# A change to a kernel

A Trainium2 kernel in raw Bass. Each change is traced through the code before it is run; then its result is given, and at the end why.

## The inputs

From the reference program:

~~~python
D_MODEL = 1024
BATCH = 1
SEQ = 2048
DEPTH = 1
GDN_HEAD_DIM = 128
GDN_WIDTH = D_MODEL // 2
GDN_HEADS = GDN_WIDTH // GDN_HEAD_DIM
GDN_CONV = 4
CHUNK = 64
SC_WIDTH = D_MODEL - GDN_WIDTH
SC_GROUPS = 8
SC_CONV = 3
MIX_WIDTH = GDN_WIDTH + SC_WIDTH
IN_COLS = 4 * GDN_WIDTH + 2 * GDN_HEADS + 3 * SC_WIDTH
N_MEM = 256
XATTN_HEADS = 4
XATTN_HEAD_DIM = D_MODEL // XATTN_HEADS
D_FF = ((8 * D_MODEL + 3 * 256 - 1) // (3 * 256)) * 256
EPS = 1e-6
kernel_name = "hybrid_gdn_shortconv_memxattn_block"
_drawn_inputs = setup_inputs
def setup_inputs(seed: int = 0) -> dict:
    key = jax.random.key(seed)
    ks = jax.random.split(key, 24)
    f32 = jnp.float32
    L = DEPTH
    def dense(k, fan_in, shape):
        return jax.random.normal(k, shape, f32) * (fan_in ** -0.5)
    def gain(k, n):
        return 1.0 + 0.02 * jax.random.normal(k, (L, n), f32)
    dt = jnp.exp(jax.random.uniform(ks[5], (L, GDN_HEADS), f32, np.log(1e-3), np.log(1e-1)))
    return {
        "x": jax.random.normal(ks[0], (BATCH, SEQ, D_MODEL), f32),
        "mem": jax.random.normal(ks[1], (BATCH, N_MEM, D_MODEL), f32),
        "norm_mix_g": gain(ks[2], D_MODEL),
        "w_in": dense(ks[3], D_MODEL, (L, D_MODEL, IN_COLS)),
        "conv_qkv_w": dense(ks[4], GDN_CONV, (L, GDN_CONV, 3 * GDN_WIDTH)),
        "a_log": jnp.log(jax.random.uniform(ks[6], (L, GDN_HEADS), f32, 1.0, 16.0)),
        "dt_bias": dt + jnp.log(-jnp.expm1(-dt)),
        "gdn_norm_g": gain(ks[7], GDN_HEAD_DIM),
        "conv_sc_w": dense(ks[8], SC_CONV, (L, SC_CONV, SC_WIDTH)),
        "sc_norm_g": gain(ks[9], SC_WIDTH),
        "w_out": dense(ks[10], MIX_WIDTH, (L, MIX_WIDTH, D_MODEL)),
        "norm_x_g": gain(ks[11], D_MODEL),
        "norm_mem_g": gain(ks[12], D_MODEL),
        "w_xq": dense(ks[13], D_MODEL, (L, D_MODEL, D_MODEL)),
        "w_xk": dense(ks[14], D_MODEL, (L, D_MODEL, D_MODEL)),
        "w_xv": dense(ks[15], D_MODEL, (L, D_MODEL, D_MODEL)),
        "w_xo": dense(ks[16], D_MODEL, (L, D_MODEL, D_MODEL)),
        "norm_ffn_g": gain(ks[17], D_MODEL),
        "w_gate": dense(ks[18], D_MODEL, (L, D_MODEL, D_FF)),
        "w_up": dense(ks[19], D_MODEL, (L, D_MODEL, D_FF)),
        "w_down": dense(ks[20], D_FF, (L, D_FF, D_MODEL)),
        "norm_final_g": 1.0 + 0.02 * jax.random.normal(ks[21], (D_MODEL,), f32),
    }
def setup_inputs(seed=0):
    import zlib
    import numpy as np
    out = dict(_drawn_inputs(seed))
    spreads = {}
    factors = {'gdn_norm_g': 7.845,
     'sc_norm_g': 4.825,
     'norm_x_g': 8.0,
     'norm_mem_g': 8.0,
     'norm_ffn_g': 4.748,
     'norm_final_g': 2.747}
    for name, (base, spread) in spreads.items():
        noise = np.random.default_rng([zlib.crc32(name.encode()), seed]).standard_normal(out[name].shape)
        drawn = base * np.exp(spread * noise) if base else spread * noise
        out[name] = __import__('jax').numpy.asarray(drawn.astype(out[name].dtype))
    for name, factor in factors.items():
        out[name] = (out[name] * factor).astype(out[name].dtype)
    return out
~~~

## The kernel

This version passes the check below. Parts that the changes do not touch are left out, as marked.

~~~python
import concourse.bass as bass
from concourse import mybir
from contextlib import ExitStack
f32 = mybir.dt.float32
f32r = mybir.dt.float32r
ACT = mybir.ActivationFunctionType
ALU = mybir.AluOpType
AX = mybir.AxisListType
P = 128
SEQ = 2048
D = 1024
KT = D // P
HALF = 1024
NHALF = SEQ // HALF
TT = HALF // P
# ... lines 16 to 77 left out
def block_kernel(nc, x, mem, w_units, w_ab, conv_w, sc_w, a_log, dt_bias, gdn_g, sc_g,
                 g_mix, g_mem, g_x, g_ffn, g_fin, out):
    ctx = ExitStack()
    with ctx:
# ... lines 82 to 229 left out
        PS = ctx.enter_context(nc.psum_tensor("PS", [P, 8, 512], f32))
# ... lines 231 to 236 left out
        S = {}
# ... lines 238 to 249 left out
        sems("gct_ready gc_stored ldg ld0 ld1 ldz0 ldz1 sq_ready sqh_ready sql_ready rln_ready rn_ready gu_ready diff_ready egb_ready relu_ready "
             "dec_ready decm_ready am0_ready am_ready kqn_ready qdec_ready kbg_ready "
             "kdec_ready vb_ready a_ready attn_ready x_ready xe_ready t_ready ym_ready wt_ready vnew_ready "
             "s_ready osq_ready ossum_ready ost_ready oln_ready oy_ready ostep on_ready oo_ready "
             "o_stored")
# ... lines 255 to 262 left out
        def bank(b, n=1):
# ... lines 264 to 530 left out
        def load_mix(act, half, kk):
            act.dma_start((mix_first if kk < 2 else mixraw)[:, kk % 2, :],
                          mix_d[(kk + KT // 2) % KT, :, bass.ds(half * HALF, HALF)])\
                .then_inc(S[f"mix_in{kk % 2}"], 16)
# ... lines 535 to 538 left out
        def squares(act, half, m, par, first=False):
# ... lines 540 to 586 left out
        def store_o(act, half, m):
            act.wait_ge(S["oo_ready"], half * TT + m + 1)
            act.dma_start(mix_d[0:NH, :, bass.ds(half * HALF + m * P, P)]
                          .rearrange("h p t -> p h t"), oo[:, :, :]).then_inc(S["o_stored"], 16)
# ... lines 591 to 593 left out
        def sc_rms(act, R, c, b=2):
# ... lines 595 to 810 left out
        def part_hi(act, half, j, s, k, first=False):
# ... lines 812 to 856 left out
        def gates_dve(dve, half, late):
# ... lines 858 to 883 left out
            dve.wait_ge(S["oo_ready"], half * TT)
# ... lines 885 to 901 left out
            step("sp", lambda: dve.scalar_tensor_tensor(flat(g["t3"]), flat(g["t0"]), 0.0,
                                                        flat(g["t3"]), ALU.max, ALU.add))
# ... lines 904 to 971 left out
        def output_o(dve, n, m, par):
            dve.wait_ge(S["ont_full"], n + 1)
            dve.wait_ge(S["o_stored"], n * 16)
            dve.wait_ge(S[f"ldz{par}"], (n - par) * 8 + 16)
            dve.scalar_tensor_tensor(hflat(oo[:, :, :]), bank(7), gdng[:, 0:1],
                                     hflat(zz[:, par, :, :]), ALU.mult, ALU.mult)\
                .then_inc(S["oo_ready"], 1)
# ... lines 979 to 1001 left out
        def sc_y_product(dve, R, c):
            dve.wait_ge(S[f"sc_step{c}"], R * 3 + 3)
            dve.wait_ge(S[f"sc_full{c}"], R * 3 + 3)
            dve.wait_ge(S["y_stored"], R * 32)
            dve.tensor_tensor(sc_y[:, c, :], sc_acc[:, c, :], bank(c), ALU.mult)\
                .then_inc(S[f"scy_ready{c}"], 1)
# ... lines 1008 to 1019 left out
        def chunk_dve(dve, half, m, par, j, first, last):
            n = half * TT + m
            R = half * 4 + j
            A = dec[par]
            gram = bank(5, 2).rearrange("p b (h s t) -> p b h s t", h=2, s=2)
            two = lambda t: t.rearrange("p (b h) t -> p b h t", b=2)
            for step in STEPS:
                l = int(step[1]) if step[0] in "yx" else 0
                if step == "gram":
                    if not first:
                        output_scale(dve, n - 1)
                    dve.wait_ge(S["gram_full"], n + 1)
                    dve.wait_ge(S["decm_ready"], n * 3 + 3)
                    dve.tensor_tensor(two(am0[:, :, :]), gram[:, :, :, 0, :], two(am0[:, :, :]),
                                      ALU.mult).then_inc(S["am0_ready"], 1)
                    dve.tensor_tensor(two(A[:, 0, :, :]), gram[:, :, :, 0, :], two(A[:, 0, :, :]),
                                      ALU.mult).then_inc(S["a_ready"], 1)
                if step == "a1t":
                    if first:
                        for c in range(2):
                            dve.wait_ge(S[f"st_stored{c}"], (half + 1) * NH * 4 * 16)
                    dve.wait_ge(S["vt_full"], n + 1)
                    dve.wait_ge(S["vn_full"], n)
                    dve.tensor_tensor(vb[:, :, :], r4(bank(3)), gate("beta", m), ALU.mult)\
                        .then_inc(S["vb_ready"], 1)
                    dve.wait_ge(S["a1t_full"], n + 1)
                    dve.tensor_tensor(Xm[:, :, :], over_heads(ident[:, :]), r4(bank(2)),
                                      ALU.subtract).then_inc(S["x_ready"], 1)
                    even_columns(dve, n, 1)
                    if not first:
                        outputs_scaled(dve, n - 1)
                    if par == 1:
                        sc_u_product(dve, R, 0)
                    elif not first:
                        sc_y_product(dve, R - 1, 1)
                if step == "y1":
                    dve.tensor_tensor(two(A[:, 1, :, :]), gram[:, :, :, 1, :], two(A[:, 1, :, :]),
                                      ALU.mult).then_inc(S["attn_ready"], 1)
                if step[0] == "x":
                    dve.wait_ge(S["xy_full"], n * 6 + l)
                    dve.wait_ge(S["x_ready"], n * LEVELS + l)
                    dve.tensor_tensor(
                        odd_blocks(Xm[:, :, :], l), odd_blocks(Xm[:, :, :], l),
                        bank(4)[:, 0:NH * P // 2].rearrange("p (m c) -> p m c", c=1 << l),
                        ALU.subtract).then_inc(S["x_ready"], 1)
                    if l < LEVELS - 1:
                        even_columns(dve, n, l + 1)
                if step == "x1":
                    dve.wait_ge(S["kt_full"], n + 1)
                    dve.wait_ge(S["w_full"], n)
                    dve.tensor_tensor(kbg[:, :, :], r4(bank(7)), gate("nbeg", m), ALU.mult)\
                        .then_inc(S["kbg_ready"], 1)
                    if par == 0 and not first:
                        sc_normalise(dve, R - 1, j - 1, 0)
                if step == "x2":
                    dve.wait_ge(S["kv_full"], n)
                    dve.tensor_tensor(kdec[:, :, :], r4(bank(7)), gate("fdec", m), ALU.mult)\
                        .then_inc(S["kdec_ready"], 1)
                    if par == 1:
                        sc_u_product(dve, R, 1)
                if step == "x3" and not first:
                    output_o(dve, n - 1, m - 1, 1 - par)
                if step == "x4":
                    if not last:
                        differences(dve, half, m + 1, 1 - par, False)
                    if par == 0 and not first:
                        sc_normalise(dve, R - 1, j - 1, 1)
                if par == 1 and step in ("x1", "x3", "x4"):
                    sc_tap(dve, R, j, 0, {"x1": 0, "x3": 1, "x4": 2}[step])
                if par == 1 and step == "x5":
                    sc_tap(dve, R, j, 1, 0)
                    sc_tap(dve, R, j, 1, 1)
                if par == 1 and step == "x6":
                    sc_tap(dve, R, j, 1, 2)
                    dve.tensor_copy(sc_halo[:, bass.ds(j, 1), :].rearrange("p n k -> p (n k)"),
                                    sc_u[:, HALF:HALF + 2]).then_inc(S["sc_halo_out"], 1)
                if par == 0 and step == "y6":
                    dve.wait_ge(S["sc_halo_out"], R)
                    dve.tensor_copy(sc_u[:, 0:2], sc_halo[:, bass.ds(j, 1), :]
                                    .rearrange("p n k -> p (n k)")).then_inc(S["sc_halo_in"], 1)
                if step == "x6" and par == 1:
# ... lines 1101 to 1106 stand in the diff
                        .then_inc(S["ossum_ready"], 1)
                    dve.wait_ge(S["ossum_ready"], n + 1)
                    dve.tensor_scalar(ost["t"][:, :], ost["ss"][:, :], 1.0 / HD, EPS, ALU.mult,
                                      ALU.add).then_inc(S["ost_ready"], 1)
                    dve.wait_ge(S["kv_full"], n + 1)
                    dve.wait_ge(S["s_ready"], n * 4)
                    for hh in range(NH):
                        dve.scalar_tensor_tensor(
                            state[:, hh, :], state[:, hh, :],
                            G["elast"][:, bass.ds(m, 1), hh:hh + 1].rearrange("p n h -> p (n h)"),
                            r4(bank(3))[:, hh, :], ALU.mult, ALU.add).then_inc(S["s_ready"], 1)
# ... lines 1118 to 1124 stand in the diff
            sc_normalise(dve, R, 3, 1)
            output_o(dve, n, TT - 1, 1)
        def prep_lo(dve, item):
            src, hi, lo = prep_halves(item)
            if item[0] == "p":
                i = int(item[1:])
                dve.wait_ge(S["pr_full"], PREP[item] + 1)
                dve.wait_ge(S[f"pr_stored{i % 4}"], i // 4 * 16)
                dve.tensor_copy(hi[:, CH:D], src[:, CH:D]).then_inc(S["pr_lo"], 1)
            else:
                dve.wait_ge(S["pr_hi"], PREP[item] + 1)
                dve.tensor_tensor(lo, src, hi.bitcast(f32), ALU.subtract).then_inc(S["pr_lo"], 1)
        def att_max(dve, half, hp, t):
            q = tile_no(half, hp, t)
            par = t % 2
            dve.wait_ge(S["s_full"], q + 1)
            if t >= 2:
                dve.wait_ge(S["p_exp"], q - 1)
            dve.tensor_reduce(smx[:, par, 2, :], bank(par).rearrange("p (e s) -> p e s", e=2),
                              AX.X, ALU.max).then_inc(S["mx_step"], 1)
            dve.wait_ge(S["mx_step"], q + 1)
            dve.tensor_scalar(smx[:, par, 0, :], smx[:, par, 2, :], -XD ** -0.5, None, ALU.mult)\
                .then_inc(S["mx_ready"], 1)
        def att_scale(dve, half, hp, t):
            q = tile_no(half, hp, t)
            par = t % 2
            dve.wait_ge(S["p_exp"], q + 1)
            dve.reciprocal(smx[:, par, 3, :], smx[:, par, 1, :]).then_inc(S["rs_ready"], 1)
            dve.wait_ge(S["rs_ready"], q + 1)
            dve.tensor_tensor(pp[:, par, :, :], pp[:, par, :, :],
                              smx[:, par, 3, :].unsqueeze(2).broadcast_to([P, 2, N_MEM]), ALU.mult)\
                .then_inc(S["p_ready"], 1)
        def att_pt_lo(dve, half, hp, t):
            dve.wait_ge(S["pt_hi"], tile_no(half, hp, t) + 1)
            dve.tensor_tensor(flat(pt_lo[:, t % 3, :, :]), bank(2 + t % 2),
                              flat(pt_hi[:, t % 3, :, :]).bitcast(f32), ALU.subtract)\
                .then_inc(S["pt_lo"], 1)
        def group_lo(dve, half, g):
            hi, lo = group_halves(g)
            dve.wait_ge(S["tr_hi"], group_tr_hi(half, g))
            dve.tensor_tensor(lo, group_out(g), hi.bitcast(f32), ALU.subtract)\
                .then_inc(S[f"tr_lo{g % 2}"], 1)
        def x_sum(dve, half, name):
            kind, p = name.split(".")[0], int(name.split(".")[1])
            def done(other):
                g = GROUPS.index((other, p))
                dve.wait_ge(S[f"tr_full{g % 2}"], group_count(half, g) + 1)
            def made(other):
                dve.wait_ge(S["combined"], combs(half, f"{other}.{p}"))
            left, right = h[:, p, :], h[:, p + 4, :]
            if kind == "t1":
                done("b11")
                dve.wait_ge(S["xn_ready"], norm_no(half, 2, p + 4) + 1)
                dst, a, b = left[:, 0:CH], right[:, 0:CH], left[:, 0:CH]
            elif kind == "t3":
                made("t1")
                dst, a, b = right[:, 0:CH], right[:, CH:D], right[:, 0:CH]
            elif kind == "t2":
                done("b22")
                made("t3")
                dst, a, b = right[:, CH:D], right[:, CH:D], left[:, 0:CH]
            else:
                done("b21")
                made("t2")
                dst, a, b = left[:, CH:D], left[:, CH:D], right[:, CH:D]
            dve.tensor_tensor(dst, a, b, ALU.subtract).then_inc(S["combined"], 1)
        def weight_sums(dve, half, j, s, first=False):
            g, u = gu_raw[s]
            cols = [slice(0, CH), slice(CH, D)]
            dve.wait_ge(S[f"raw_ready{s}"], gu_loads(half, j, s))
            ops = [("s1", u[:, cols[0]], u[:, cols[1]], ALU.add),
                   ("s2", sums["s1"][:, :], g[:, cols[0]], ALU.subtract),
                   ("s4", g[:, cols[1]], sums["s2"][:, :], ALU.subtract),
                   ("s3", g[:, cols[0]], u[:, cols[0]], ALU.subtract)]
            for i, (n, a, b, op) in enumerate(ops):
                k = [p[0] for p in PRODUCTS].index(n)
                if first:
                    if i in (1, 2):
                        dve.wait_ge(S["combined"], combs(half, f"w.{i}"))
                else:
# ... lines 1205 to 1251 left out
        def sc_sums(pe, R, c, b=2):
# ... lines 1253 to 1256 left out
        def chunk_step_pe(pe, half, m, par, j, step, first, last):
# ... lines 1258 to 1263 left out
            if step == "gram":
# ... lines 1265 to 1277 left out
                pe.wait_ge(S["s_ready"], n * 4)
# ... lines 1279 to 1323 left out
            if step == "w":
                pe.wait_ge(S["x_ready"], (n + 1) * LEVELS)
                pe.wait_ge(S["kbg_ready"], n + 1)
                if last:
                    pe.wait_ge(S["oo_ready"], n)
# ... lines 1329 to 1334 left out
            if step == "v":
                pe.wait_ge(S["ym_ready"], (n + 1) * 12)
                pe.wait_ge(S["wt_ready"], n + 1)
                pe.wait_ge(S["s_ready"], n * 4)
# ... lines 1339 to 1362 left out
            if step == "x5" and not last:
                if first:
                    pe.wait_ge(S["kdec_ready"], n + 1)
                else:
                    pe.wait_ge(S["oo_ready"], n)
# ... lines 1368 to 1399 left out
        def att_out(pe, half, hp, t):
            rp = half * ROW_PASSES + R_ATT + hp
            if t == 0:
                pe.wait_ge(S["w_lo_ready"], unit(half, U_ATT) + hp * 8 + 8)
            pe.wait_ge(S["pt_lo"], tile_no(half, hp, t) + 1)
            pe.wait_ge(S[f"row_out{t % 2}"], rp * 4 + t // 2)
            for nh in range(2):
                ns = slice(nh * CH, (nh + 1) * CH)
                out_ap = PS[:, 4 + 2 * (t % 2) + nh, :]
                for kt in range(4):
                    nc.tensor.matmul(out_ap, pt_hi[:, t % 3, kt, :], vw_part(0, kt)[:, ns],
                                     start=kt == 0, stop=False)
                    nc.tensor.matmul(out_ap, pt_hi[:, t % 3, kt, :], vw_part(1, kt)[:, ns],
                                     start=False, stop=False)
                    last = nc.tensor.matmul(out_ap, pt_lo[:, t % 3, kt, :], vw_part(0, kt)[:, ns],
                                            start=False, stop=kt == 3)
            last.then_inc(S[f"row_full{t % 2}"], 1)
        def att_pe(pe, half, hp, first, group):
            for i in range(TT + 3):
                if first <= i < TT:
                    att_scores(pe, half, hp, i)
                if 2 <= i < TT + 2:
                    att_transposes(pe, half, hp, i - 2)
                if i >= 3:
                    att_out(pe, half, hp, i - 3)
                if group is not None and TT - 1 <= i < TT + 2:
                    for g in (range(0, 2), range(2, 6), range(6, 9))[i - TT + 1]:
                        group(g)
        block = ctx.enter_context(nc.Block())
        @block.sync
        def _(sp):
            def load_unit(n, source, slot):
                if not isinstance(n, int) or n >= 2:
                    sp.wait_ge(S["w_lo_ready"], n - 1)
                sp.dma_start(raw[slot][:, :], w_units[bass.ds(source, 1), :, :]
                             .rearrange("n p c -> p (n c)")).then_inc(S[f"raw_ready{slot}"], 16)
            def load_att(half, i):
                n = unit(half, U_ATT + i)
                sp.wait_ge(S["w_lo_ready"], n - 1)
                sp.dma_start(raw[i % 2][:, :], att_d[att_unit(i), :, :])\
                    .then_inc(S[f"raw_ready{i % 2}"], 16)
            def load_gain(g, before):
                sp.wait_ge(S["xn_ready"], before)
                sp.dma_start(gain[:, :], g[0:1, :].broadcast_to([P, D])).then_inc(S["gain_in"], 16)
            for dst, src in ((mem_in[:, :, :], mem.rearrange("(t p) c -> p t c", p=P)), (cw[:, :, :, :], conv_w), (scw[:, :, :], sc_w), (scg[:, :, :], sc_g),
                             (gdng[:, :], gdn_g),
                             (nega[:, :], a_log[0:1, :].broadcast_to([P, NH])),
                             (dtb[:, :], dt_bias[0:1, :].broadcast_to([P, NH]))):
                sp.dma_start(dst, src).then_inc(S["const_in"], 16)
            sp.dma_start(gain[:, :], g_mem[0:1, :].broadcast_to([P, D])).then_inc(S["gain_in"], 16)
            sp.wait_ge(S["const_made"], 9)
            sp.dma_start(raw[2][:, 0:KT * 8], w_ab).then_inc(S["const_in"], 16)
            def load_x(half, k):
                    sp.wait_ge(S["xn_ready"], half * (norm_no(0, 3, 2 * k + 1) + 1))
                    sp.dma_start(h[:, 2 * k:2 * k + 2, :], x[half * TT + 2 * k:half * TT + 2 * k + 2, :, :]
                                 .rearrange("n p c -> p n c")).then_inc(S[f"h_in{k}"], 16)
                    if k == 1:
                        sp.wait_ge(S["row_full1"], half * ROW_PASSES * 4)
                        sp.dma_start(gain_mix[:, :], g_mix[0:1, :].broadcast_to([P, D]))\
                            .then_inc(S["gain_in"], 16)
            for n in range(4 * KT):
                source = n if n < 2 * KT else SRC_ATT + (n % KT) // 2 * 4 + n % 2 + (2 if n >= 3 * KT else 0)
                if KT <= n < KT + 4:
                    load_x(0, n - KT)
                if 4 <= n < 2 * KT + 4:
                    sp.wait_ge(S["w_lo_ready"], n - 3)
                elif 2 * KT + 4 <= n < 3 * KT + 4:
                    sp.wait_ge(S["pr_full"], PREP[f"t{n - 4 - 2 * KT}"] + 1)
                elif n >= 4:
                    sp.wait_ge(S["w_lo_ready"], n - 3 - KT)
                sp.dma_start(prep_raw[n % 4][:, :], w_units[source, :, :])\
                    .then_inc(S[PREP_RAW[n % 4]], 16)
            for half in range(NHALF):
                if half > 0:
                    for k in range(TT // 2):
                        load_x(half, k)
                with sp.Fori(0, NH) as j:
                    for u in range(4):
                        load_unit(unit(half, U_QKVZ + j * 4 + u), SRC_QKVZ + j * 4 + u, u % 2)
                load_gain(g_x, norm_no(half, 1, 0))
# ... lines 1480 to 1497 stand in the diff
                    if i == 10:
                        load_gain(g_ffn, norm_no(half, 2, 0))
                    load_att(half, i)
                def load_units(dst, sem, first):
                    for i in range(2):
                        sp.dma_start(dst[i][:, :], w_units[bass.ds(first + i, 1), :, :]
                                     .rearrange("n p c -> p (n c)")).then_inc(sem, 16)
                def load_gu(j, s):
                    load_units(gu_raw[s], S[f"raw_ready{s}"], SRC_FFN + j * 6 + 2 * s)
                def load_down(j, s):
                    load_units(gu_raw[s], S[f"raw_ready{s}"], SRC_FFN + (j * 2 + s) * 6 + 4)
                def store_a(j, s):
                    made, row = of_f(half, j, s, 2, 2), bass.ds(j * 2 + s, 1)
                    sp.wait_ge(S["a_made"], made)
                    for i, c in enumerate((0, 2)):
                        sp.dma_start(a_d[row, :, i * CH:(i + 1) * CH]
                                     .rearrange("n p c -> p (n c)"), copied[s][c][:, :])\
                            .then_inc(S[f"a_stored{s}"], 16)
                def load_mid(j, s):
                    stored = 32 * (half * NPAIR + j * 2 + s + 1)
                    rows = [bass.ds((j * 2 + s) * 2 + i, 1) for i in range(2)]
                    for i in range(2):
                        sp.wait_ge(S[f"a_stored{i}"], stored)
                        sp.dma_start(mid_raw[s][i][:, :],
                                     a_d[rows[i], :, :].rearrange("n p c -> p (n c)"))\
                            .then_inc(S[f"raw_ready{s}"], 16)
                def load_h(k):
                    sp.dma_start(h[:, 2 * k:2 * k + 2, :],
                                 h_d[2 * k:2 * k + 2, :, :].rearrange("n p c -> p n c"))\
                        .then_inc(S[f"h_in{k}"], 16)
                sp.wait_ge(S["w_lo_ready"], unit(half, U_ATT + ATT_UNITS))
                for par in range(2):
                    sp.wait_ge(S[f"tr_full{par}"], transposed(half, 2))
                load_gu(0, 1)
                for t in range(TT):
                    if t == 4:
                        sp.wait_ge(S["ss_ready"], norm_no(half, 2, 3) + 1)
                        load_gu(0, 0)
                    sp.wait_ge(S[f"row_out{t % 2}"],
                               (half * ROW_PASSES + R_ATT + 1) * 4 + t // 2 + 1)
                    if t % 2 == 1:
                        sp.wait_ge(S[f"h_in{t // 2}"], h_loads(half, 3))
                    sp.dma_start(h_d[t, :, :], h[:, t, :]).then_inc(S[f"h_in{t // 2}"], 16)
                with sp.Fori(0, NPAIR - 1) as j:
                    for s in range(2):
                        split = part_no(half, j, s, SPLITS - 1) + 1
                        unit_no = SRC_FFN + (j + 1) * 6 + 2 * s
                        sp.wait_ge(S["w_lo_ready"], split)
                        load_units(gu_raw[s], S[f"raw_ready{s}"], unit_no)
                        store_a(j, s)
                last = NPAIR - 1
                sp.wait_ge(S["w_lo_ready"], part_no(half, last, 0, 5) + 1)
                sp.wait_ge(S["combined"], sums_made(half, last, 0, 4))
                load_down(0, 0)
                load_h(1)
                sp.wait_ge(S["w_lo_ready"], part_no(half, last, 1, SPLITS - 1) + 1)
                sp.wait_ge(S["raw_ready0"], down_loads(half, 0, 0) - 32)
                load_mid(0, 0)
                store_a(last, 0)
                sp.wait_ge(S["combined"], sums_made(half, last, 1, 4))
                load_down(0, 1)
                sp.wait_ge(S["prod_full"], prods(half, last, 1, 1))
                load_mid(0, 1)
                sp.wait_ge(S["a_stored0"], 32 * (half + 1) * NPAIR)
                load_h(2)
                sp.wait_ge(S["prod_full"], prods(half, last, 1, SPLITS - 1))
                load_h(0)
                store_a(last, 1)
                sp.wait_ge(S["a_stored1"], 32 * (half + 1) * NPAIR)
                load_h(3)
                with sp.Fori(0, NPAIR // 2 - 1) as j:
                    for s in range(2):
                        split, unit_no = down_no(half, j, s, 3) + 1, SRC_FFN + (j * 2 + 2 + s) * 6 + 4
                        sp.wait_ge(S["w_lo_ready"], split)
                        load_units(gu_raw[s], S[f"raw_ready{s}"], unit_no)
                        load_mid(j + 1, s)
                sp.wait_ge(S["w_lo_ready"], down_no(half, NPAIR // 2 - 1, 0, 3) + 1)
                load_down(NPAIR // 2, 0)
                load_mid(NPAIR // 2, 0)
                load_gain(g_fin, norm_no(half, 3, 0))
# ... lines 1578 to 1701 left out
        def _(act):
# ... lines 1703 to 1789 left out
            for half in range(NHALF):
                act.preload_act_table_set("natural_log_exp_and_others")
                norm_act(half, 0, lambda t: act.wait_ge(S[f"h_in{t // 2}"], h_loads(half, 1)))
# ... lines 1793 to 1844 left out
                for i in range(KT // 2):
# ... lines 1846 to 1851 left out
                    if i == 0:
                        act.wait_ge(S["oo_ready"], (half + 1) * TT)
                        act.wait_ge(S["y_stored"], (half + 1) * 16 * 8)
                        act.wait_ge(S["o_stored"], (half + 1) * 16 * TT)
# ... lines 1856 to 1897 left out
        def _(dve):
# ... lines 1899 to 1937 left out
            for half in range(NHALF):
# ... lines 1939 to 1960 left out
                def first_add(t):
                    if t % 2 == 0:
                        dve.wait_ge(S[f"h_in{t // 2}"], h_loads(half, 2))
# ... lines 1964 to 1982 left out
                def x_norm_tile(t):
                    dve.wait_ge(S[f"h_in{t // 2}"], h_loads(half, 3 + t % 2))
# ... lines 1985 to 2034 left out
                with dve.Fori(0, NPAIR - 1) as j:
                    for t in range(TT):
                        dve.wait_ge(S[f"h_in{t // 2}"], h_loads(half, 5))
# ... lines 2038 to 2041 left out
        def _(pe):
# ... lines 2043 to 2239 left out
            for half in range(NHALF):
# ... lines 2241 to 2259 left out
                    last = nc.tensor.transpose(PS[:, 6 + t // 4, t % 4 * P:(t % 4 + 1) * P],
                                               ab_t[:, t * P:(t + 1) * P], ident[:, :])
                last.then_inc(S["abt_full"], 1)
                def gc_sums():
                    nc.tensor.matmul(PS[:, 7, 0:TT * NH], upto[:, :], flat(G["g"][:, :, :]),
                                     start=True, stop=True)
                    nc.tensor.matmul(PS[:, 7, TT * NH:2 * TT * NH], ones[:, :],
                                     flat(G["g"][:, :, :]), start=True, stop=True)\
                        .then_inc(S["gate_gc_full"], 1)
                def gc_broadcast():
                    pe.wait_ge(S["gate_step_dve"], half * GATE_DVE + GD["gl"])
                    nc.tensor.transpose(PS[0:TT * NH, 4, 0:P], flat(G["gc"][:, :, :]),
                                        ident[:, :]).then_inc(S["gate_gc_full"], 1)
                    sums_gc(pe, half, 0)
                def qkvz_pe(j, final):
                    R = half * NH + j
                    for u in range(4):
                        n = unit(half, U_QKVZ + j * 4 + u)
                        pe.wait_ge(S["w_lo_ready"], n + 1)
                        for c in range(NCH):
                            g = u * 2 + c
                            b = g % 4
                            if g >= 4:
                                pe.wait_ge(S[f"qkvz_out{b}"], CONV_OUT[g - 4] + R * CONV_OUT_PER[b])
                            else:
                                pe.wait_ge(S["stage_ready"], R * 8)
                                pe.wait_ge(S[f"qkvz_out{b}"], R * CONV_OUT_PER[b])
                            for k in range(KT):
                                if final and g == 7 and k == KT // 2:
                                    gc_broadcast()
                                last = col_slice(PS[:, b, :], u, c, k)
                            last.then_inc(S[f"qkvz_full{b}"], 1)
                with pe.Fori(0, NH - 1) as j:
                    qkvz_pe(j, False)
                pe.wait_ge(S["gate_step_dve"], half * GATE_DVE + GD["g"])
                gc_sums()
                qkvz_pe(NH - 1, True)
                for b in range(2):
                    pe.wait_ge(S[f"qkvz_out{b}"], (half + 1) * NH * CONV_OUT_PER[b])
                def chunk_pe(m, par, j, first, last):
                    R = half * 4 + j
                    n_u = unit(half, U_MIX + j * 3)
                    done = par * CHUNK_SLICES
                    for step, fill in zip(STEPS, FILL_FIRST if first else FILL_LAST if last else FILL):
                        chunk_step_pe(pe, half, m, par, j, step, first, last)
                        for s in range(done, done + fill):
                            u, c, k = s // (NCH * KT), s // KT % NCH, s % KT
                            if k == 0:
                                if c == 0:
                                    pe.wait_ge(S["w_lo_ready"], n_u + u + 1)
                                if u == 0:
                                    pe.wait_ge(S[f"scy_ready{c}"], R)
                                elif u == 1:
                                    pe.wait_ge(S["c_out"], R * 2 + c + 1)
                                else:
                                    pe.wait_ge(S["u_ready"], R * 2 + c + 1)
                            product = col_slice(PS[:, c, :], u, c, k)
                            if k == KT - 1:
                                product.then_inc(S[f"sc_full{c}"], 1)
                        done += fill
                chunk_pe(0, 0, 0, True, False)
                with pe.Fori(0, 3) as j:
                    chunk_pe(j * 2 + 1, 1, j, False, False)
                    chunk_pe(j * 2 + 2, 0, j + 1, False, False)
                chunk_pe(TT - 1, 1, 3, False, True)
                n = half * TT + TT - 1
                def outputs_left():
                    pe.wait_ge(S["attn_ready"], n + 1)
                    sc_sums(pe, half * 4 + 3, 1, 6)
                    pe.wait_ge(S["wt_ready"], n + 1)
                    transpose_o(pe, n)
                for i in range(KT // 2):
                    hi = [mix_rows(i)[0][:, k, :] for k in (0, 1)]
                    lo = [mix_rows(i)[1][:, k, :] for k in (0, 1)]
                    final = i == KT // 2 - 1
                    n_u = unit(half, U_OUT + 2 * i)
                    def ready(t, i=i):
                        if t == 0:
                            pe.wait_ge(S["mix_lo_ready"], half * KT + 2 * i + 2)
                        if t == 0 and i == 0:
                            for c in range(NCH):
                                pe.wait_ge(S[f"scy_ready{c}"], (half + 1) * 4)
                        if t == 1 and i == 0:
                            pe.wait_ge(S["scln_ready"], half * 8 + 7)
                            pe.wait_ge(S["vnew_ready"], n + 1)
                    if final:
                        pe.wait_ge(S["oo_ready"], (half + 1) * TT)
                        pe.wait_ge(S["s_ready"], (half + 1) * TT * 4)
                        pe.wait_ge(S["scyn_ready"], (half + 1) * 8)
                    row_pass(half, half * ROW_PASSES + i, n_u, [2 * i % 4, 2 * i % 4 + 1], hi, lo,
                             ready, 1 if final else None,
                             (lambda: att_scores(pe, half, 0, 0)) if final else None,
                             outputs_left if i == 0 else None)
                transpose_last(half, 1)
                att_pe(pe, half, 0, 1, None)
                att_pe(pe, half, 1, 0, lambda g: transpose_group(half, g))
                first_gate_up(half)
                gate_up_pe(half, 0, 1)
                with pe.Fori(0, NPAIR - 1) as j:
                    for s in range(2):
                        gate_up_pe(half, j + 1, s)
                pe.wait_ge(S["joined"], half * NF * JOINS + (NF - 1) * JOINS + 3)
                with pe.Fori(0, NPAIR // 2) as j:
                    for s in range(2):
                        down_pass(half, j, s)
                down_pass(half, NPAIR // 2, 0)
_VECTORS = {"g_mix": "norm_mix_g", "g_mem": "norm_mem_g", "g_x": "norm_x_g",
            "g_ffn": "norm_ffn_g", "g_fin": "norm_final_g"}
def _units(inputs):
    import numpy as np
    def columns(w, first, count):
        w = w[:, first:first + count * P].reshape(KT, P, count, P)
        return w.transpose(2, 1, 0, 3).reshape(count, P, D)
    def rows(w):
        return w.reshape(-1, P, D)
    w = {k: np.asarray(inputs[k])[0] for k in
         ("w_in", "w_out", "w_xq", "w_xk", "w_xv", "w_xo", "w_gate", "w_up", "w_down")}
    width = NH * HD
    q, k, v, z = (columns(w["w_in"], i * width, NH) for i in range(4))
    first = 4 * width + 2 * NH
    b, c, hh = (columns(w["w_in"], first + i * width, 4) for i in range(3))
    wo = rows(w["w_out"])
    xq, xo = columns(w["w_xq"], 0, KT), rows(w["w_xo"])
    gate, up, down = columns(w["w_gate"], 0, FF // P), columns(w["w_up"], 0, FF // P), rows(w["w_down"])
    parts = [columns(w["w_xk"], 0, KT), rows(w["w_xv"])]
    parts += [np.stack([q, k, v, z], 1).reshape(-1, P, D)]
    parts += [np.stack([c, hh, b], 1).reshape(-1, P, D)]
    parts += [np.concatenate([wo[4:], wo[:4]])]
    parts += [np.concatenate([xq.reshape(XH, 2, P, D), xo.reshape(XH, 2, P, D)], 1)
              .reshape(-1, P, D)]
    parts += [np.concatenate([np.stack([gate, up], 1).reshape(NPAIR, 4, P, D),
                              down.reshape(NPAIR, 2, P, D)], 1).reshape(-1, P, D)]
    units = np.concatenate(parts)
    ab = w["w_in"][:, 4 * width:first].reshape(KT, P, 2 * NH).transpose(1, 0, 2).reshape(P, -1)
    return units, ab
def kernel(**inputs):
    import numpy as np
    import concourse.bacc as bacc
    from concourse.bass_utils import run_bass_kernel_spmd
    a = {k: np.asarray(v) for k, v in inputs.items()}
    units, ab = _units(a)
    arrays = {
        "x": a["x"].reshape(SEQ // P, P, D),
        "mem": a["mem"].reshape(N_MEM, D),
        "w_units": units,
        "w_ab": ab,
        "conv_w": a["conv_qkv_w"][0].reshape(4, 3, NH, P).transpose(3, 2, 1, 0),
        "sc_w": a["conv_sc_w"][0].reshape(3, 4, P).transpose(2, 1, 0),
        "a_log": a["a_log"].reshape(1, NH),
        "dt_bias": a["dt_bias"].reshape(1, NH),
        "gdn_g": a["gdn_norm_g"].reshape(P, 1),
        "sc_g": a["sc_norm_g"].reshape(4, P, 1).transpose(1, 0, 2),
    }
    for name, source in _VECTORS.items():
        arrays[name] = a[source].reshape(1, D)
    arrays = {k: np.ascontiguousarray(v) for k, v in arrays.items()}
    nc = bacc.Bacc("TRN2", target_bir_lowering=False, num_devices=1)
    aps = {k: nc.dram_tensor("in_" + k, v.shape, mybir.dt.from_np(v.dtype),
                             kind="ExternalInput").ap() for k, v in arrays.items()}
    out = nc.dram_tensor("out", (SEQ // P, P, D), f32, kind="ExternalOutput").ap()
    block_kernel(nc, out=out, **aps)
    r = run_bass_kernel_spmd(nc, [{"in_" + k: v for k, v in arrays.items()}], core_ids=[0])
    return r.results[0]["out"].reshape(1, SEQ, D)
~~~

## The check

Each version is built for the chip and then run in the instruction-level simulator with its race detector on. The run must end, and the outputs must be finite and agree with the reference within bounds. A version can fail by a data race, a semaphore race, a deadlock, NaN or inf, wrong values, a read of memory that it has not written, or a refusal by the build. The simulator fills memory that was never written with NaN and refuses most reads of bytes that still belong to an earlier tile.

## Change 1, to the kernel above

~~~diff
--- before.py
+++ after.py
@@ -1101,6 +1101,8 @@
                     sc_y_product(dve, R, 0)
                 if step == "w" and not last:
                     normalise(dve, n + 1, 1 - par)
+                if step == "w" and last:
+                    sc_y_product(dve, R, 1)
                 if step == "o":
                     dve.wait_ge(S["osq_ready"], n + 1)
                     dve.tensor_reduce(ost["ss"][:, :], osq[:, :, :], AX.X, ALU.add)\
@@ -1118,7 +1120,6 @@
         def end_dve(dve, half, add):
             R = half * 4 + 3
             n = half * TT + TT - 1
-            sc_y_product(dve, R, 1)
             normalise_o(dve, n)
             sc_normalise(dve, R, 3, 0)
             add(0)
@@ -1480,18 +1481,21 @@
                 with sp.Fori(0, 4) as j:
                     for u in range(3):
                         load_unit(unit(half, U_MIX + j * 3 + u), SRC_MIX + j * 3 + u, u)
+                def load_residual(k):
+                    sp.dma_start(h[:, 2 * k:2 * k + 2, :],
+                                 x[half * TT + 2 * k:half * TT + 2 * k + 2, :, :]
+                                 .rearrange("n p c -> p n c")).then_inc(S[f"h_in{k}"], 16)
                 for kk in range(KT):
                     load_unit(unit(half, U_OUT + kk), SRC_OUT + kk, kk % 2)
                     if kk == 1:
                         sp.wait_ge(S["vnew_ready"], (half + 1) * TT)
                         sp.wait_ge(S["kv_full"], (half + 1) * TT)
-                        for k in range(TT // 2):
-                            if k == 3:
-                                sp.wait_ge(S["oo_ready"], (half + 1) * TT)
-                                sp.wait_ge(S["o_stored"], (half + 1) * 16 * TT)
-                            sp.dma_start(h[:, 2 * k:2 * k + 2, :],
-                                         x[half * TT + 2 * k:half * TT + 2 * k + 2, :, :]
-                                         .rearrange("n p c -> p n c")).then_inc(S[f"h_in{k}"], 16)
+                        for k in range(3):
+                            load_residual(k)
+                    if kk == 3:
+                        sp.wait_ge(S["oo_ready"], (half + 1) * TT)
+                        sp.wait_ge(S["o_stored"], (half + 1) * 16 * TT)
+                        load_residual(3)
                 for k in range(4):
                     sp.wait_ge(S[f"pr_stored{k}"], 4 * 16)
                 for i in range(ATT_UNITS):
~~~

### Trace

1. The hunks in order.
- `chunk_dve`, step "w": adds `sc_y_product(dve, R, 1)` when `last`. It touches `sc_y[:, 1, :]`, `sc_acc[:, 1, :]`, PSUM bank 1, and the semaphores `sc_step1`, `sc_full1`, `y_stored`, `scy_ready1`.
- `end_dve`: removes the same call from the front.
- Sync queue: defines `load_residual(k)`. It writes `h[:, 2k:2k+2, :]` from `x` and increments `h_in{k}` by 16.
- Sync queue, `kk == 1`: now only k = 0, 1, 2.
- Sync queue, `kk == 3`: the waits on `oo_ready` and `o_stored`, then `load_residual(3)`.

2. Is the product issued exactly once per half? `last` is true only for `TT - 1`, which has par 1 and j 3, so in the chunk R = half * 4 + 3. `end_dve` has the same R. For half 0 that is R = 3 and for half 1 it is R = 7. The other rounds get c = 1 through `elif not first: sc_y_product(dve, R - 1, 1)` at "a1t" with par 0: rounds 0 to 2 in half 0 and 4 to 6 in half 1. `scy_ready1` therefore ends at 4 and 8, which is what the row pass waits for with `(half + 1) * 4`. The counts close.

3. Are the inputs of the earlier product complete?
- `sc_step1 >= R*3+3` is 12 for R = 3. The last tap is `sc_tap(dve, R, j, 1, 2)` at step "x6".
- Step "w" needs all levels of X: PE's "w" waits `x_ready >= (n+1)*LEVELS`, reached through the x steps. The order of `STEPS` is left out. If "w" follows "x6" in it, as that dependency suggests, the tap is issued first, and the explicit wait covers completion on the same engine.
- `sc_full1 >= 12` is the third group (u = 2, c = 1) of round 3, slices 40 to 47 of 48.
- `y_stored >= R*32` is 96 for R = 3. With `(half+1)*16*8` per half there are 8 stores, two per round, so 96 means the stores of rounds 0 to 2. Their last normalise is `sc_normalise(dve, R - 1, j - 1, 1)` at "x4" of the par 0 chunk with j = 3, before the last chunk begins.
Data order closes on these three waits.

4. Does DVE at "w" now wait for something PE can issue only after a later DVE step? PE issues slices 40 to 47 between chunk steps by `FILL_LAST`, which is left out, so the worst case is all of them after the final step.
- What DVE still has after "w": `ossum_ready`, `ost_ready` and the four `s_ready` increments of step "o".
- PE's printed waits in the chunk include these: "gram" has `s_ready >= n*4`, "w" has `x_ready`, `kbg_ready` and `oo_ready >= n`, "v" has `ym_ready`, `wt_ready` and `s_ready >= n*4`. Each DVE item there belongs to chunk n-1 or to an earlier step; `output_o(dve, n - 1, ...)` runs at "x3".
- The fill waits for u = 2 on DVE's work are `u_ready >= R*2+c+1`, incremented by DVE from `sc_u_product` at "a1t" and "x2", both earlier.
- `vnew_ready`, `wt_ready` and `ym_ready` are incremented nowhere in the `chunk_dve` body, so another engine makes them. The ACT code for this is left out. A cycle would need ACT to wait for `ost_ready` or `s_ready` of chunk n before making `vnew`. DVE's own "o" step waits for `kv_full >= n+1` before updating the state, so the kv product cannot hang on that update.
Even with every fill at the end, nothing printed makes PE need DVE's "o" step. The wait delays DVE but closes no visible cycle.

5. Does the earlier read of bank 1 collide? The Trainium skill's PSUM page says accesses by different engines to one bank and quadrant at once are an error. PE's last write to bank 1 in the round is the group that raised `sc_full1`. PE is a program-ordered matmul stream, and the increment is on the last product, so earlier ones are done too. PE's first row pass has `scy_ready{c} >= (half + 1) * 4` before reusing these banks, and `outputs_left` sums into bank 6 with `sc_sums(pe, half * 4 + 3, 1, 6)`. PE's other chunk steps share the bank only if a left-out line uses 0 or 1; the printed DVE reads of chunk results are banks 2 to 7. The window closes.

6. Does `end_dve` lose an order it needed? Its next calls are `normalise_o(dve, n)`, `sc_normalise(dve, R, 3, 0)`, `add(0)` and `sc_normalise(dve, R, 3, 1)`. The last needs round-3 sums derived from `sc_y` c = 1, made by PE after the squares, which follow `scy_ready1`. That increment now comes earlier. Consumers waiting on it only become free sooner. Whether ACT's squares for c = 1 write a scratch still read by c = 0 depends on left-out code. The printed lines show only that `scy_ready1` is its own semaphore.

7. Residual k = 0 to 2. In the old text they were issued at `kk == 1` after `vnew_ready` and `kv_full`, ahead of the k = 3 waits. The new text issues the same three after the same two waits. Nothing moves.

8. Residual 3, memory. The waits `oo_ready >= (half+1)*TT` (8, 16) and `o_stored >= (half+1)*16*TT` (128, 256) still stand directly ahead of the write of `h[:, 6:8]`. The write moves later, so no reader of the old bytes is newly exposed. The consumer side is `first_add(6)` with `dve.wait_ge(S["h_in3"], h_loads(half, 2))`. The increment count is one 16 per half as before, so neither a premature read nor a wrong count arises.

9. Can units 2 and 3 now be unable to load before residual 3 is needed? With base B = `unit(half, U_OUT)`: unit B+2 waits `w_lo_ready >= B+1` (unit B split), and unit B+3 waits `w_lo_ready >= B+2` (units B and B+1 split).
- Row pass 0 uses exactly the units B and B+1, so both are split before any of its tiles. `first_add(6)` consumes pass 0's tile 6, which cannot exist before those splits. Sync therefore reaches `load_residual(3)` without any tile 6 work.
- Its other waits are `output_o(dve, n, TT - 1, 1)` in `end_dve` and ACT's `store_o`, neither depending on `h_in3` in printed code. `add(0)` in `end_dve` needs `h_in0`, issued at `kk == 1`.
The feared cycle does not form.

10. Units B+2 and B+3 may now land before `oo_ready`. Is anything overwritten? They go to `raw[0]` and `raw[1]`, whose prior contents are units B and B+1, freed by the `w_lo_ready` waits. These same slots already receive B and B+1 before `o_stored`, so the raw buffers are not oo or zz memory in use. The split destinations are slots 2 and 3 by `[2 * i % 4, 2 * i % 4 + 1]`; their addresses and guards are left out. An alias of one with a late GDN buffer would be newly exposed, but no printed line shows one.

11. Did another queue lean on the old delay? ACT's mix loads have their own waits, `oo_ready`, `y_stored` and `o_stored` at i == 0. PE's final pass has `oo_ready` and `s_ready`. `raw_ready1` gets units B+1 and B+3, separated by the wait for B+1's split, so no two loads on it are in flight together. Closed.

12. Weighing. No certain fault was found. The riskiest new wait is DVE on `sc_full1` at "w" of the last chunk, closed by PE's fill waits `u_ready >= R*2+c+1`, which are earlier DVE work. The remaining risks are a hidden dependency making that wait circular, and hidden aliasing of the weight slots split earlier. The forecast is a pass.

Verdict before the run: it passes the check (chance of passing: 77 in 100).

### Result

The version failed with a data race.

~~~text
PsumBankConflict: PSUM bank conflict (core 0): PE WRITE(PS) and the earlier DVE READ(PS) both use PSUM bank 3, partitions 0-31, and nothing orders them: the earlier instruction is DVE instruction #527 and engine PE is only synchronized with DVE instructions through #523.
Prior Instruction I-7305 : DVE TensorScalarPtr out=[dt.float32@state_69_set+384:[[512, 128], [1, 128]]] in=[dt.float32@state_69_set+384:[[512, 128], [1, 128]], dt.float32@gate_elast_81_set+31:[[32, 128], [1, 1]], dt.float32@PS_set+1920:[[4096, 128], [1, 128]]] op0=AluOpType.mult reverse0=False op1=AluOpType.add reverse1=False apply_transpose=False is_tensor_scalar_addr=False is_scalar_tensor_tensor=True is_tensor_tensor_scan=False negate_second_output=False  update:S[s_ready]++1
Current Instruction I-12470 :  PE Matmult out=[dt.float32@PS_set+1536:[[4096, 128], [1, 512]]] in=[dt.float32r@w_hi0_93_set+512:[[1024, 128], [1, 512]], dt.float32r@mix_even_hi_128_set+128:[[2048, 128], [1, 128]]] start_tensor_calc=True stop_tensor_calc=False tile_size=(128, 128) tile_position=(0, 0) 
~~~

## Trying a fix

The message pairs PE's write at PS+1536, bank 3, with DVE #527's read at PS+1920: 1536 + 3*128, so head 3 of the state update. `elast` offset 31 is 7*4+3, the last chunk. PE's operands, `w_hi0` +512 and `mix_even_hi` +128, give row pass 0, tile 1, second column half. PE is ordered only through #523, before the four updates #524 to #527. Previously `scy_ready1` came from `end_dve`, after them, so the tile 0 wait for `(half + 1) * 4` covered them. Moving the product to step "w" removed that cover; `vnew_ready` concerns an earlier value, and the final pass's `s_ready` wait comes later. PE needs all `(half + 1) * TT * 4` updates before tile 1. Waiting there leaves tile 0 and the earlier product free.

~~~diff
--- before.py
+++ after.py
@@ -2347,4 +2347,5 @@
                             pe.wait_ge(S["scln_ready"], half * 8 + 7)
                             pe.wait_ge(S["vnew_ready"], n + 1)
+                            pe.wait_ge(S["s_ready"], (half + 1) * TT * 4)
                     if final:
                         pe.wait_ge(S["oo_ready"], (half + 1) * TT)
~~~

The counts 32 and 64 are reached only after the last head's update, so bank 3 is free before tile 1. The old tile 0 wait implied the same updates, and they need `kv_full` from PE's finished chunk, so no new cycle is expected. The main risk is another left-out consumer, likely ACT's squares, that relied on the later `scy_ready1`; a scratch race there could have been hidden. A pass remains more likely. Chance of passing: 84 in 100.

The patched version passed the check.

The run confirms that the added `s_ready` wait orders bank 3 and that no other race or deadlock shows in the simulator; the patched version was not run on a chip. It cures the fault and keeps both parts of the change. Tile 1 waits for the state updates, as it already did before the change through tile 0's wait. That `row_pass`, left out, calls `ready(1)` before tile 1's first write was a guess, which the pass supports.

## Why change 1 failed

Two engines' accesses to one PSUM bank within the same 32 partitions must be ordered by waits. Here PE's write had to come after DVE's read. The check's message and the Trainium skill's PSUM page agree on this. Before the change, the late `scy_ready1` gave that order by its place on DVE. On a chip, overlap can raise `PSUM_COLLISION`, and a matmul landing before the read corrupts the state; whether timing brings it about was not run.

The trace in hindsight. Step 6 failed: "Consumers waiting on it only become free sooner." It assumed that a wait on `scy_ready1` guards only `sc_y`. Being free sooner is the hazard where PE then reuses PSUM. Listing what DVE issues between the new and old positions shows the reduce, the `tensor_scalar` and the four updates reading bank 3. Step 5 examined only bank 1, though it noted DVE reads of "banks 2 to 7".

The printed `ready` held no `s_ready` wait for i == 0. The waits of step 11, "PE's final pass has `oo_ready` and `s_ready`", give no cover here: `final` is i = 3, after pass 0 has written its tiles. Step 4 asked about deadlock alone, and the pass verdict in step 12 weighed only that and aliasing of weight slots. The patched version puts the wait in pass 0, where the bank is first reused.

To carry over. When an instruction that increments a semaphore moves earlier on its engine, list the instructions it passes over. For each PSUM bank or buffer that they read or write, find what still orders the other engines' conflicting accesses that the semaphore used to order.
